# A change to a kernel

A Trainium2 kernel in raw Bass. Each change is traced through the code before it is run; then its result is given, and at the end why.

## The inputs

From the reference program:

~~~python
D_MODEL = 1024
BATCH = 1
SEQ = 256
DEPTH = 1
HEAD_DIM = 64
N_HEADS_MOBA = 8
N_HEADS_RWKV = 8
W_MOBA = N_HEADS_MOBA * HEAD_DIM
W_RWKV = N_HEADS_RWKV * HEAD_DIM
MOBA_BLOCK = 256
MOBA_TOPK = 3
Q_CHUNK = 32
NUM_BUCKETS = 32
MAX_DISTANCE = 1024
D_FF = 2816
DECAY_LORA = 64
AAA_LORA = 64
GATE_LORA = 160
RMS_EPS = 1e-6
GN_EPS = HEAD_DIM * 1e-5
IN_COLS = 3 * W_MOBA + 3 * W_RWKV + 2 * D_MODEL
kernel_name = "hybrid_moba_rwkv7_macaron"
_drawn_inputs = setup_inputs
def setup_inputs(seed: int = 0) -> dict:
    key = jax.random.key(seed)
    ks = iter(jax.random.split(key, 48))
    L, D = DEPTH, D_MODEL
    nrm = lambda shape, s: s * jax.random.normal(next(ks), shape, jnp.float32)
    uni = lambda shape, lo, hi: jax.random.uniform(next(ks), shape, jnp.float32, lo, hi)
    return {
        "x": jax.random.normal(next(ks), (BATCH, SEQ, D), jnp.float32),
        "rel_bias": nrm((NUM_BUCKETS, N_HEADS_MOBA), 0.1),
        "norm_ffn1": 1.0 + nrm((L, D), 0.05),
        "ffn1_gate": _dense(next(ks), (L, D, D_FF), D),
        "ffn1_up": _dense(next(ks), (L, D, D_FF), D),
        "ffn1_down": _dense(next(ks), (L, D_FF, D), D_FF),
        "norm_mix": 1.0 + nrm((L, D), 0.05),
        "w_in": _dense(next(ks), (L, D, IN_COLS), D),
        "mix_rkv": uni((L, 3, W_RWKV), 0.0, 1.0),
        "mix_wag": uni((L, 3, D), 0.0, 1.0),
        "w_lora_a": _dense(next(ks), (L, D, DECAY_LORA), D),
        "w_lora_b": _dense(next(ks), (L, DECAY_LORA, W_RWKV), DECAY_LORA, 0.1),
        "w0": uni((L, W_RWKV), -6.5, -1.5),
        "a_lora_a": _dense(next(ks), (L, D, AAA_LORA), D),
        "a_lora_b": _dense(next(ks), (L, AAA_LORA, W_RWKV), AAA_LORA, 0.1),
        "a0": nrm((L, W_RWKV), 0.1),
        "g_lora_a": _dense(next(ks), (L, D, GATE_LORA), D),
        "g_lora_b": _dense(next(ks), (L, GATE_LORA, W_RWKV), GATE_LORA),
        "k_k": 0.85 + nrm((L, W_RWKV), 0.05),
        "k_a": 1.0 + nrm((L, W_RWKV), 0.05),
        "r_k": nrm((L, N_HEADS_RWKV, HEAD_DIM), 0.1),
        "ln_x_w": 1.0 + nrm((L, W_RWKV), 0.05),
        "ln_x_b": nrm((L, W_RWKV), 0.02),
        "proj_a": _dense(next(ks), (L, W_MOBA, D), W_MOBA),
        "proj_b": _dense(next(ks), (L, W_RWKV, D), W_RWKV),
        "w_out": _dense(next(ks), (L, D, D), D),
        "norm_ffn2": 1.0 + nrm((L, D), 0.05),
        "ffn2_gate": _dense(next(ks), (L, D, D_FF), D),
        "ffn2_up": _dense(next(ks), (L, D, D_FF), D),
        "ffn2_down": _dense(next(ks), (L, D_FF, D), D_FF),
        "norm_final": 1.0 + nrm((D,), 0.05),
    }
def setup_inputs(seed=0):
    import zlib
    import numpy as np
    out = dict(_drawn_inputs(seed))
    spreads = {}
    factors = {'rel_bias': 6.669,
     'w_lora_a': 8.0,
     'w_lora_b': 8.0,
     'a_lora_a': 4.762,
     'a_lora_b': 4.783,
     'a0': 4.563,
     'k_k': 5.559,
     'k_a': 3.994,
     'ln_x_w': 4.118,
     'ln_x_b': 8.0,
     'norm_ffn2': 2.935}
    for name, (base, spread) in spreads.items():
        noise = np.random.default_rng([zlib.crc32(name.encode()), seed]).standard_normal(out[name].shape)
        drawn = base * np.exp(spread * noise) if base else spread * noise
        out[name] = __import__('jax').numpy.asarray(drawn.astype(out[name].dtype))
    for name, factor in factors.items():
        out[name] = (out[name] * factor).astype(out[name].dtype)
    return out
~~~

## The kernel

This version passes the check below. Parts that the changes do not touch are left out, as marked.

~~~python
from contextlib import ExitStack
import concourse.bass as bass
from concourse import mybir
import numpy as np
F32 = mybir.dt.float32
F32R = mybir.dt.float32r
ALU = mybir.AluOpType
ACT = mybir.ActivationFunctionType
P = 128
T = 256
D = 1024
KD = D // P
# ... lines 13 to 28 left out
NDOWN = len(KS) * D // W
# ... lines 30 to 36 left out
N_PROJ = N_GATE + 2 * D // W
N_OUT = N_PROJ + D // W
N_FFN2 = N_OUT + D // W
# ... lines 40 to 42 left out
for _name, _cols in (("norm_ffn1", KD), ("norm_mix", KD), ("norm_ffn2", KD), ("norm_final", KD),
                     ("mix_wag", 3 * KD), ("mix_rkv", 3 * HT), ("w0", HT), ("a0", HT), ("k_k", HT),
                     ("k_a", HT), ("r_k", HT), ("ln_x_w", HT), ("ln_x_b", HT)):
    VECS[_name] = (sum(c for _, c in VECS.values()), _cols)
NVEC = sum(c for _, c in VECS.values())
CONSTS = ("ident", "mean_d", "head_sum", "head_mean")
C_EPS = 2 * P
C_FIRST = C_EPS + 2
CCOL = {name: i * P + (2 if i >= 2 else 0) for i, name in enumerate(CONSTS)}
CHUNK = ("sui", "centre", "low_a", "low_r", "g2", "lev2", "lev4", "lev8", "lev16", "lev32")
KCOL = {name: len(CONSTS) * P + 2 + i * C for i, name in enumerate(CHUNK)}
# ... lines 54 to 57 left out
C_ALL = C_NEG + 384
def shape_constants():
# ... lines 60 to 63 left out
    mats = {
        "ident": eye, "mean_d": np.full((P, P), 1.0 / D),
# ... lines 66 to 87 left out
x_in0 x_in1 w0_mid w0_in w1_in vec_in first_in const_in gain1_in gain1_T gain1_ready vecT x_T x_loaded vec_ready
# ... lines 89 to 106 left out
final_T final_copied final_copied_act out_stored
""".split()
def trunk(nc, A, consts, out):
    bias_dram = nc.dram_tensor("bias_rows", (H, 16, 384), F32, kind="Internal").ap()
    with ExitStack() as ctx:
        def sb(name, shape, dt=F32, scope=ctx):
            return scope.enter_context(nc.sbuf_tensor(name, shape, dt))
        sg = {n: ctx.enter_context(nc.semaphore(n)) for n in SIGNALS}
        w_landed = [ctx.enter_context(nc.semaphore(f"w_landed{i}")) for i in range(2)]
        two = [ctx.enter_context(nc.psum_tensor(f"two{i}", [P, 2, 512], F32)) for i in range(4)]
        bank = [two[i // 2][:, i % 2] for i in range(8)]
# ... lines 118 to 121 left out
        cst = sb("cst", [P, C_ALL])
# ... lines 123 to 128 left out
        def mat(name):
            return cst[:, CCOL[name]:CCOL[name] + P]
        def inner(name):
            return cst[:, KCOL[name]:KCOL[name] + C].unsqueeze(1).to_broadcast([P, 2 * HT, C])
        def inner4(name):
            return cst[:, KCOL[name]:KCOL[name] + C].unsqueeze(1).unsqueeze(1).to_broadcast([P, 2, HT, C])
# ... lines 135 to 140 left out
        ident = mat("ident")
# ... lines 142 to 144 left out
        with ExitStack() as sc:
# ... lines 146 to 153 left out
            out_tok = sb("out_tok", [P, 2, D], scope=sc)
            x_tok = sb("x_tok", [P, 2, D], scope=sc)
            raw3 = h_f
            raw2 = out_tok[:].rearrange("p a d -> p (a d)").rearrange("p (c w) -> p c w", c=KD)
# ... lines 158 to 160 left out
        with ExitStack() as mix:
# ... lines 162 to 195 left out
            with ExitStack() as sc:
# ... lines 197 to 200 left out
                flat = out_tok[:].rearrange("p a d -> p (a d)")
# ... lines 202 to 216 left out
                bias = mb("bias", [P, H, T], scope=sc)
                lg = mb("lg", [P, 2, 3 * P], scope=sc)
                pt = mb("pt", [P, 2, 3 * P], scope=sc)
                stat = mb("stat", [P, H, 8], scope=sc)
                qk = mb("qk", [P, 2 * HT, T], scope=sc)
                va = AXX[:].rearrange("p a J j t -> p a (J j t)")[:, 2:4]
            with ExitStack() as sc:
                NA = mb("NA", [P, 2, 2, HT, C], scope=sc)
                KK = mb("KK", [P, 2, 2, HT, 2 * C], scope=sc)
                G = mb("G", [P, 2, 2, HT, C], scope=sc)
                state = mb("state", [P, 2, HT, C], scope=sc)
                gx = mb("gx", [P, HT, P], scope=sc)
                gs = mb("gs", [P, 2, 2 * H], scope=sc)
                BR = mb("BR", [P, 2, 2, 2, HT, C], scope=sc)
                RR, bct = BR[:, 0], BR[:, 1]
                kct = mb("kct", [P, 2, 2, HT, C], scope=sc)
                TT = vv[:].rearrange("p j t -> p (j t)").rearrange("p (J j s t) -> p s J j t", s=2, J=2, j=HT)
                TTs = vv[:].rearrange("p j t -> p (j t)").rearrange("p (J j a) -> p J j a", J=2, j=HT)
                IU = kkn[:].rearrange("p j t -> p (j t)").rearrange("p (s J j t) -> p s J j t", s=2, J=2, j=HT)
                ASa, ASx, rhf = TT, IU, G
            tokens_scope.close()
            with ExitStack() as sc:
                ybhi = mb("ybhi", [P, HT, T], F32R, scope=sc)
                yblo = mb("yblo", [P, HT, T], F32R, scope=sc)
                pa = mb("pa", [P, 2, 2, T], scope=sc)
                mg = mb("mg", [P, KD, T], scope=sc)
                mhi = mb("mhi", [P, KD, T], F32R, scope=sc)
                mlo = mb("mlo", [P, KD, T], F32R, scope=sc)
# ... lines 245 to 252 stand in the diff
                  A["ffn2_gate"][0].rearrange("(c p) f -> p c f", p=P)]
        up_w = [A["ffn1_up"][0].rearrange("(c p) f -> p c f", p=P),
                A["ffn2_up"][0].rearrange("(c p) f -> p c f", p=P)]
        down_w = [A["ffn1_down"][0].rearrange("(c p) f -> p c f", p=P),
                  A["ffn2_down"][0].rearrange("(c p) f -> p c f", p=P)]
        w_in = A["w_in"][0].rearrange("(c p) f -> p c f", p=P)
        proj_w = [A["proj_a"][0].rearrange("(c p) f -> p c f", p=P),
                  A["proj_b"][0].rearrange("(c p) f -> p c f", p=P)]
# ... lines 261 to 266 stand in the diff
            src = (src if len(src.shape) == 1 else src.rearrange(flat)).rearrange("(c p) -> c p", p=P)
            engine.dma_start(vec_rows[at:at + cols, :], src).then_inc(signal, 16)
        block = ctx.enter_context(nc.Block())
        @block.sync
        def _(sp):
            def load(n, half, slot, src, kts=KD, first=0):
                if not isinstance(n, int) or n >= 2:
# ... lines 274 to 280 stand in the diff
            for f, base, down in FFN:
                if f == 0:
                    sp.dma_start(raw[0][:, 0:2], gate_w[0][:, 0:2, 0:W]).then_inc(w_landed[0], 16)
                    sp.dma_start(raw[0][:, 2:4], gate_w[0][:, 2:4, 0:W]).then_inc(sg["w0_mid"], 16)
                    sp.wait_ge(sg["x_in0"], 16)
                    sp.dma_start(raw[0][:, 4:KD], gate_w[0][:, 4:KD, 0:W]).then_inc(sg["w0_in"], 16)
                    sp.wait_ge(sg["x_in1"], 16)
                    sp.dma_start(raw[1][:, 0:4], up_w[0][:, 0:4, 0:W]).then_inc(sg["w1_in"], 16)
                    sp.wait_ge(w_landed[0], 16)
                    sp.dma_start(raw[1][:, 4:KD], up_w[0][:, 4:KD, 0:W]).then_inc(w_landed[1], 16)
                    sp.dma_start(raw2, gate_w[0][:, :, W:2 * W]).then_inc(w_landed[0], 16)
                    sp.dma_start(cst[:, C_FIRST:C_ALL], consts[:, C_FIRST:C_ALL]).then_inc(sg["const_in"], 16)
                    for name in list(VECS)[1:]:
                        vector_rows(sp, name, sg["vec_in"])
                    sp.dma_start(rel[:], A["rel_bias"]).then_inc(sg["vec_in"], 16)
                    sp.wait_ge(w_landed[1], 16)
                    sp.dma_start(raw3[:], up_w[0][:, :, W:2 * W]).then_inc(w_landed[1], 16)
                    sp.wait_ge(sg["lo_ready"], 1)
                    sp.wait_ge(w_landed[0], 32)
                    sp.dma_start(raw[0][:], gate_w[0][:, :, 2 * W:3 * W]).then_inc(w_landed[0], 16)
                    sp.wait_ge(sg["lo_ready"], 2)
                    sp.wait_ge(w_landed[1], 32)
                    sp.dma_start(raw[1][:], up_w[0][:, :, 2 * W:3 * W]).then_inc(w_landed[1], 16)
                else:
                    load(base, base // 2, 0, gate_w[f][:, :, 0:W])
                    load(base + 1, base // 2, 1, up_w[f][:, :, 0:W])
                with sp.Fori(1 if f else 3, NG) as i:
                    load(2 * i + base, None, 0, gate_w[f][:, :, bass.ts(i, W)])
                    load(2 * i + base + 1, None, 1, up_w[f][:, :, bass.ts(i, W)])
                with sp.Fori(0, D // W // 2) as jp:
                    for t in range(6):
                        k0 = sum(KS[:t % 3])
                        load(6 * jp + (down + t), None, t % 2,
                             down_w[f][:, k0:k0 + KS[t % 3], bass.ds(jp * (2 * W) + (t // 3) * W, W)], KS[t % 3])
                if f == 0:
                    with sp.Fori(0, 3 * WM // W // 2) as i:
                        for s in range(2):
                            load(2 * i + N_RKV + s, None, s,
                                 w_in[:, :, bass.ds(i * (2 * W) + (3 * WM + s * W), W)])
                    with sp.Fori(0, 3 * WM // W // 2) as i:
                        for s in range(2):
                            load(2 * i + N_QK + s, None, s, w_in[:, :, bass.ds(i * (2 * W) + s * W, W)])
                    with sp.Fori(0, 2 * D // W // 2) as i:
                        for s in range(2):
                            load(2 * i + N_GATE + s, None, s,
                                 w_in[:, :, bass.ds(i * (2 * W) + (6 * WM + s * W), W)])
                    for c in range(D // W):
                        s, cols = c % 2, slice(c * W, (c + 1) * W)
                        if c < 2:
                            sp.wait_ge(sg["lo_ready"], N_PROJ + c - 1)
                        else:
                            sp.wait_ge(sg["pa_lo"], c - 1)
                        sp.dma_start(raw[s][:, 0:HT], proj_w[0][:, :, cols]).then_inc(sg[f"pa_in{s}"], 16)
                        if c >= 2:
                            sp.wait_ge(sg["lo_ready"], N_PROJ + c - 1)
                        sp.dma_start(raw[s][:, HT:2 * HT], proj_w[1][:, :, cols]).then_inc(w_landed[s], 16)
                    with sp.Fori(0, D // W // 2) as i:
# ... lines 338 to 349 stand in the diff
        def _(pool):
            lora_a = [A[name][0].rearrange("(c p) n -> p c n", p=P) for name in ("w_lora_a", "a_lora_a", "g_lora_a")]
            pool.wait_ge(sg["first_in"], 16)
            for a in range(0, P, 32):
                for h in range(2):
                    one_hot = ident[a:a + 32, a + 16 * h:a + 16 * h + 1].to_broadcast([32, HD])
                    nc.gpsimd.tensor_copy(pick[a:a + 32, h * HD:(h + 1) * HD], one_hot).then_inc(sg["pick_ready"], 1)
            pool.wait_ge(sg["pick_ready"], 8)
            pool.wait_ge(sg["multiplied"], 1)
            nc.gpsimd.memset(lora_whi[:, :, 4 * P + 64:5 * P].bitcast(F32), 0.0).then_inc(sg["pads_zero"], 1)
            nc.gpsimd.memset(lora_wlo[:, :, 4 * P + 64:5 * P].bitcast(F32), 0.0).then_inc(sg["pads_zero"], 1)
            pool.wait_ge(sg["multiplied"], 3)
            pool.dma_start(s_wa[:, :, 0:DL], lora_a[0]).then_inc(sg["lora_a_in"], 16)
            pool.wait_ge(sg["multiplied"], 4)
            pool.dma_start(s_wa[:, :, DL:P], lora_a[1]).then_inc(sg["lora_a_in"], 16)
            for half in range(2):
                ks_ = slice(4 * half, 4 * half + 4)
                pool.wait_ge(sg["multiplied"], 5 + half)
                pool.dma_start(s_g[:, ks_], lora_a[2][:, ks_]).then_inc(sg["lora_a_in"], 16)
            pool.wait_ge(sg["multiplied"], 7)
            pool.wait_ge(sg["bias_row_sb"], 1)
            pool.dma_start(bias_dram, bias_sb[:].unsqueeze(1).to_broadcast([H, 16, 384])).then_inc(sg["bias_out"], 16)
            pool.wait_ge(sg["vec_ready"], 1)
            pool.wait_ge(sg["lora_a_in"], 64)
            for c in range(KD):
                nc.gpsimd.tensor_scalar(m_wa[:, c, 0:DL], s_wa[:, c, 0:DL], v("mix_wag", c), None,
                                        ALU.mult).then_inc(sg["lora_mix"], 1)
                nc.gpsimd.tensor_scalar(m_wa[:, c, DL:P], s_wa[:, c, DL:P], v("mix_wag", KD + c), None,
                                        ALU.mult).then_inc(sg["lora_mix"], 1)
# ... lines 379 to 421 left out
            for J in range(2):
                pool.wait_ge(sg["kk_raw"], 2 * J + 2)
                both = cst[:, KCOL["low_a"]:KCOL["low_a"] + 2 * C].unsqueeze(1).to_broadcast([P, 2 * HT, 2 * C])
# ... lines 425 to 450 left out
        def _(act):
# ... lines 452 to 471 left out
            def rms_root(q, cols=slice(0, T)):
                act.wait_ge(sg["mean_sq"], q)
                nc.scalar.activation(rstd[:, cols], bank[4][:, cols], ACT.Sqrt,
                                     bias=cst[:, C_EPS:C_EPS + 1]).then_inc(sg["rms_ready"], 1)
            def h_hi(q, j, dst):
# ... lines 477 to 483 left out
                for m in range(2):
                    src = x[:, 2 * j + m] if q else bank[X_BANKS[j]][:, m * T:(m + 1) * T]
                    last = nc.scalar.activation(dst[:, 2 * j + m], src, ACT.Identity, scale=v(GAINS[q], 2 * j + m))
# ... lines 487 to 498 left out
            def ffn(f, base, down):
                g0 = NG * f
                def body(i, nexts):
# ... lines 502 to 515 left out
                    nc.scalar.activation(hid_hi[:, bass.ds(i * 2, 2)], prod[:], ACT.Copy).then_inc(sg["hid_hi"], 1)
# ... lines 517 to 521 left out
                        lora_part_hi("mix", 24, slice(3 * P, 4 * P), m_g[1][:, :, 0:P], slice(4, KD))
                def nexts(i):
                    return [lambda s=s: hi(2 * i + (base + 2 + s), i + (base // 2 + 2), s) for s in range(2)]
                if f == 1:
                    rms_root(2)
                body(0, nexts(0) if f else [lambda: None, fourth_hi])
                if f == 0:
                    act.wait_ge(sg["vecT"], 1)
                    nc.scalar.activation(vec[:, KD:NVEC], bank[5][:, KD:NVEC], ACT.Copy).then_inc(sg["vec_ready"], 1)
                if f == 0:
                    for i in range(1, 8):
                        body(i, nexts(i))
                with act.Fori(1 if f else 8, NG - 1) as i:
                    body(i, nexts(i))
                body(NG - 1, [lambda s=s: hi(down + s, down // 2 + 1, s) for s in range(2)])
                if f == 0:
                    act.wait_ge(sg["vec_ready"], 1)
                for s in range(NDOWN):
                    if s == NDOWN - 1 and f == 0:
                        h_hi(1, 3, hhi_m)
                        square(1, 3)
                    if s + 2 < NDOWN:
                        hi(down + s + 2, (down + s + 2) // 2 + 1, s % 2, KS[(s + 2) % 3])
                    elif f == 0:
                        hi(down + s + 2, (down + s + 2) // 2 + 1, s % 2)
                    if s % 3 == 2 and s < NDOWN - 1 and f == 0:
                        h_hi(1, s // 3, hhi_m)
                        square(1, s // 3)
                    if s % 3 == 2 and s < NDOWN - 1 and f == 1:
# ... lines 551 to 556 stand in the diff
            act.wait_ge(sg["gain1_ready"], 1)
            for j in range(4):
                h_hi(0, j, hhi_f)
                first_hi(0, j)
            for j in range(4):
                act.wait_ge(sg[f"x_in{j // 2}"], 16)
                if j:
                    act.wait_ge(sg["first_norm"], j)
                nc.scalar.activation(prod[:].rearrange("p m t -> p (m t)"),
                                     x_tok[:, j % 2, j // 2 * (D // 2):(j // 2 + 1) * (D // 2)], ACT.Square,
                                     accum_out=tok[:, j:j + 1]).then_inc(sg["first_norm"], 1)
                if j < 3:
                    first_hi(1, j)
            act.wait_ge(sg["first_norm"], 5)
            nc.scalar.activation(tok[:, 6:8], tok[:, 4:6], ACT.Sqrt, bias=cst[:, C_EPS:C_EPS + 1],
                                 scale=1.0 / D).then_inc(sg["rms_ready"], 1)
            first_hi(1, 3)
            act.wait_ge(w_landed[0], 32)
            act.wait_ge(sg["multiplied"], 1)
            nc.scalar.activation(whi[0][:, 0:4], raw2[:, 0:4], ACT.Copy).then_inc(sg["first_hi"], 1)
            nc.scalar.activation(whi[0][:, 4:KD], raw2[:, 4:KD], ACT.Copy).then_inc(sg["hi_ready"], 1)
            act.wait_ge(sg["first_norm"], 8)
            nc.scalar.activation(rstd[:, 0:T], bank[4][:, 0:T], ACT.Copy).then_inc(sg["first_norm"], 1)
            nc.scalar.activation(idle[:, 0:1], idle[:, 0:1], ACT.Silu)
            ffn(0, N_FFN1, N_DOWN1)
            def weights_exp(h):
                act.wait_ge(sg["logits"], 2 * h + 2)
                for q, (lo_, hi_) in enumerate(((0, 2 * P), (2 * P, 3 * P))):
                    nc.scalar.activation(lg[:, h % 2, lo_:hi_], lg[:, h % 2, lo_:hi_], ACT.Exp,
# ... lines 586 to 690 left out
            def norm_root(J):
                act.wait_ge(sg["gvar"], J + 1)
                nc.scalar.activation(gs[:, J, 0:H], bank[NORM_BANKS[J]][:, 0:H], ACT.Sqrt,
                                     bias=cst[:, C_EPS + 1:C_EPS + 2]).then_inc(sg["gstd"], 1)
# ... lines 695 to 735 left out
            nc.scalar.activation(gs[:, 0, 0:2], cst[:, C_EPS:C_EPS + 2], ACT.Sqrt)
# ... lines 737 to 758 left out
            hi_half(2, 0)
            normed_hi(1)
            gate_sigmoid(6)
            gate_sigmoid(7)
            hi_half(3, 0)
            for c in range(4):
                if c < 2:
                    hi_half(c + 2, 1)
                if c >= 2:
                    hi_at(N_PROJ + c + 2)
                act.wait_ge(sg["merged"], c + 1)
                nc.scalar.activation(mhi[:, 2 * c:2 * c + 2], mg[:, 2 * c:2 * c + 2], ACT.Copy).then_inc(sg["m_hi"], 1)
            for c in range(3):
                hi_at(N_OUT + c + 2)
                h_hi(2, c, hhi_f)
                square(2, c)
            act.wait_ge(w_landed[1], 16 * landings(N_FFN2 + 1))
            act.wait_ge(sg["multiplied"], N_FFN2)
            nc.scalar.activation(whi[1][:, 0:4], raw[1][:, 0:4], ACT.Copy).then_inc(sg["first_hi"], 1)
            h_hi(2, 3, hhi_f)
            square(2, 3)
            nc.scalar.activation(whi[1][:, 4:KD], raw[1][:, 4:KD], ACT.Copy).then_inc(sg["hi_ready"], 1)
            ffn(1, N_FFN2, N_DOWN2)
            act.wait_ge(sg["x_ffn_odd"], 1)
            nc.scalar.activation(idle[:, 1:2], idle[:, 1:2], ACT.Sqrt)
            act.wait_ge(sg["x_ffn_even"], 1 + KD)
            nc.scalar.activation(prod[:, 0], x[:, KD - 2], ACT.Square).then_inc(sg["last_sq"], 1)
            act.wait_ge(sg["x_ffn_odd"], 1 + KD)
# ... lines 787 to 797 stand in the diff
            chain = [0]
            def link(ins):
                chain[0] += 1
                ins.then_inc(sg["dve_chain"], 1)
                dve.wait_ge(sg["dve_chain"], chain[0])
            def lo(n, slot, kts=KD):
                dve.wait_ge(sg["hi_ready"], n + 1)
                nc.vector.tensor_tensor(wlo[slot][:, 0:kts], raw[slot][:, 0:kts],
                                        whi[slot][:, 0:kts].bitcast(F32), ALU.subtract).then_inc(sg["lo_ready"], 1)
            def first_lo(n, i):
                if i == 3:
                    dve.wait_ge(sg["hi_ready"], n + 1)
                else:
                    dve.wait_ge(sg["first_hi"], 3 * n + i + 1)
                ks_ = slice(2 * i, 2 * i + 2)
                nc.vector.tensor_tensor(wlo[n][:, ks_], raw[n][:, ks_], whi[n][:, ks_].bitcast(F32), ALU.subtract)\
                    .then_inc(sg["lo_ready"] if i == 3 else sg["first_lo"], 1)
            def gained_lo(q, j):
                dve.wait_ge(sg["hhi_ready"], 4 * q + j + 1)
                hh, hl = (hhi_m, hlo_m) if q == 1 else (hhi_f, hlo_f)
                for m in range(2):
                    src = x[:, 2 * j + m] if q else bank[X_BANKS[j]][:, m * T:(m + 1) * T]
                    last = nc.vector.scalar_tensor_tensor(out=hl[:, 2 * j + m], in0=src, scalar=v(GAINS[q], 2 * j + m),
                                                          in1=hh[:, 2 * j + m].bitcast(F32), op0=ALU.mult,
                                                          op1=ALU.subtract)
                last.then_inc(sg["hlo_ready"], 1)
            def square_sum(q, c):
                dve.wait_ge(sg["sq_one"], 3 * (q - 1) + c)
                dve.wait_ge(sg["sq_sum"], 5 * q - 5 + c)
# ... lines 827 to 844 left out
            def ffn(f, base, down, third_lo=None):
                g0 = NG * f
                def body(i, nexts):
# ... lines 848 to 877 left out
                    nc.vector.tensor_tensor(hid_lo[:, bass.ds(i * 2, 2)], prod[:],
                                            hid_hi[:, bass.ds(i * 2, 2)].bitcast(F32),
# ... lines 880 to 902 left out
                if f == 0:
                    for i in range(1, 9):
                        body(i, nexts(i))
                        if i == 1:
                            dve.wait_ge(sg["bias_row"], 1)
                            nc.vector.tensor_tensor(bias_sb[:], bank[6][0:H, 0:384], cst[0:H, C_NEG:C_NEG + 384],
# ... lines 909 to 914 left out
                for s in range(NDOWN):
# ... lines 916 to 922 left out
                    if s % 3 == 1:
                        for m in range(2):
                            if m == 0:
                                dve.wait_ge(sg["down_first"], j + f * (D // W) + 1)
# ... lines 927 to 931 left out
                            if f == 1:
                                dve.wait_ge((sg["x_ffn_even"], sg["x_ffn_odd"])[m], j + f * (D // W) + 2)
# ... lines 934 to 959 left out
            for j in range(2):
                nc.vector.tensor_scalar(prod[:, 0, j * P:(j + 1) * P], ident, tok[:, 6 + j:7 + j], float(D),
# ... lines 962 to 1015 left out
            def logits(i):
# ... lines 1017 to 1021 left out
                for q, (at, keys) in enumerate(((0, 2 * P), (2 * P, P))):
# ... lines 1023 to 1036 left out
            for c in range(12):
# ... lines 1038 to 1076 left out
                if c == 8:
# ... lines 1078 to 1080 left out
                    for b in range(2):
                        bs = slice(64 * b, 64 * b + 64)
                        eye = cst[bs, C_SUI:C_SUI + C].unsqueeze(1).to_broadcast([64, HT, C])
# ... lines 1084 to 1267 left out
                    lo_half(c + 2, 1)
                if c == 2:
                    lo(N_PROJ + c + 2, c % 2)
                elif c == 3:
                    dve.wait_ge(sg["hi_ready"], N_PROJ + c + 3)
                    nc.vector.tensor_tensor(wlo[1][:, 0:4], raw[1][:, 0:4], whi[1][:, 0:4].bitcast(F32), ALU.subtract)
                dve.wait_ge(sg["m_hi"], c + 1)
                nc.vector.tensor_tensor(mlo[:, 2 * c:2 * c + 2], mg[:, 2 * c:2 * c + 2],
                                        mhi[:, 2 * c:2 * c + 2].bitcast(F32), ALU.subtract).then_inc(sg["m_lo"], 1)
            nc.vector.tensor_tensor(wlo[1][:, 4:KD], raw[1][:, 4:KD], whi[1][:, 4:KD].bitcast(F32), ALU.subtract)\
                .then_inc(sg["lo_ready"], 1)
            for c in range(4):
                dve.wait_ge(sg["multiplied"], N_OUT + c + 1)
                nc.vector.tensor_tensor(x[:, 2 * c:2 * c + 2], x[:, 2 * c:2 * c + 2], bank2(4 + c % 2),
                                        ALU.add).then_inc(sg["x_mix"], 1)
                dve.wait_ge(sg["x_mix"], c + 1)
                if c < 3:
                    lo(N_OUT + c + 2, c % 2)
                    gained_lo(2, c)
                    if c:
                        square_sum(2, c)
            dve.wait_ge(sg["first_hi"], 8)
            nc.vector.tensor_tensor(wlo[1][:, 0:4], raw[1][:, 0:4], whi[1][:, 0:4].bitcast(F32), ALU.subtract)\
                .then_inc(sg["first_lo"], 1)
            gained_lo(2, 3)
            square_sum(2, 3)
            halves_sum(9)
            dve.wait_ge(sg["hi_ready"], N_FFN2 + 2)
            nc.vector.tensor_tensor(wlo[1][:, 4:KD], raw[1][:, 4:KD], whi[1][:, 4:KD].bitcast(F32), ALU.subtract)\
# ... lines 1297 to 1305 stand in the diff
            mm = nc.tensor.matmul
            def part(dst, lhsT, rhs, start=False):
                return mm(dst, lhsT, rhs, start=start, stop=True, skip_group_check=True)
            def three(dst, slot, k_, cols, xh, xl, start, stop):
                mm(dst, whi[slot][:, k_, cols], xl, start=start, stop=False)
                mm(dst, wlo[slot][:, k_, cols], xh, start=False, stop=False)
                return mm(dst, whi[slot][:, k_, cols], xh, start=False, stop=stop)
            def strip(j):
                return slice(32 * j, 32 * j + 32)
            def mean_square(q):
                pe.wait_ge(sg["sq_sum"], 5 * q)
                if q == 1:
                    for j in range(2):
                        part(bank[4][:, T + j:T + j + 1], sqsum[:, 0, j * P:(j + 1) * P], mat("mean_d")[:, 0:1], j == 0)
                for j in range(4):
                    last = part(bank[4][strip(j), 0:T], mat("mean_d")[:, strip(j)], sqsum[:, 0], q != 1)
                last.then_inc(sg["mean_sq"], 1)
            def columns(dst, slot, hh, hl, q=None, ks=range(KD)):
                for m in range(2):
                    if q is not None and m == 1:
                        mean_square(q)
                    for c in ks:
                        if q is not None and m == 0 and c % 2 == 0:
                            pe.wait_ge(sg["hlo_ready"], 4 * q + c // 2 + 1)
                        last = three(dst[:, m * T:(m + 1) * T], slot, c, slice(m * P, (m + 1) * P),
                                     hh[:, c], hl[:, c], c == ks[0], c == ks[-1])
                return last
            def late_pair(dst, slot, hh, hl, signal, first):
# ... lines 1334 to 1341 left out
                            last = part(dst[:, m * T:(m + 1) * T], whi[slot][:, c, cols], hh[:, c])
                return last
            def first_chunk(n):
                s = n % 2
                for pair in range(4):
                    pe.wait_ge(sg["hlo_ready"], pair + 1)
                    if pair == (2 if n == 2 else 3):
                        pe.wait_ge(sg["lo_ready"], n + 1)
                    elif pair < 3:
                        pe.wait_ge(sg["first_lo"], 7 if n == 2 else 3 * n + pair + 1)
                    if n == 2 and pair == 0:
                        pe.wait_ge(sg["gate_taken"], 1)
                    if n == 1 and pair == 3:
                        pe.wait_ge(sg["first_norm"], 7)
                        for j in range(2):
                            last = part(bank[4][:, j * P:(j + 1) * P], mat("mean_d"), prod[:, 0, j * P:(j + 1) * P], j == 0)
                        last.then_inc(sg["first_norm"], 1)
                    for m in range(2):
                        for c in (2 * pair, 2 * pair + 1):
                            dst, cols = bank[s][:, m * T:(m + 1) * T], slice(m * P, (m + 1) * P)
                            part(dst, whi[s][:, c, cols], hlo_f[:, c], m + c == 0)
                            part(dst, wlo[s][:, c, cols], hhi_f[:, c])
                            last = part(dst, whi[s][:, c, cols], hhi_f[:, c])
                last.then_inc(sg["multiplied"], 1)
            def ffn(f, base, down, q):
                g0 = NG * f
                def chunk(i, s, q_=None, led=False):
                    pe.wait_ge(sg["lo_ready"], 2 * i + (base + 1 + s))
                    if not isinstance(i, int) or i + g0 > 0:
# ... lines 1371 to 1377 stand in the diff
                    first_chunk(1)
                    first_chunk(2)
                    pe.wait_ge(sg["vec_in"], 16 * len(VECS))
                    pe.wait_ge(sg["gain1_ready"], 1)
                    nc.tensor.transpose(bank[5][:, 0:NVEC], vec_rows[:], ident[0:NVEC, 0:NVEC]).then_inc(sg["vecT"], 1)
                    pe.wait_ge(sg["const_in"], 16)
                    pe.wait_ge(sg["x_loaded"], 4)
                    mm(bank[6][0:H, 0:384], rel[:], cst[0:NB, C_HOT:C_HOT + 384], start=True, stop=True)\
                        .then_inc(sg["bias_row"], 1)
                    chunk(1, 1, led=True)
                else:
                    pe.wait_ge(sg["lo_ready"], base + 1)
                    pe.wait_ge(sg["gate_taken"], g0)
                    late_pair(bank[0], 0, hhi_f, hlo_f, "hlo_ready", 4 * q + 1).then_inc(sg["multiplied"], 1)
                    pe.wait_ge(sg["first_lo"], 8)
                    pe.wait_ge(sg["up_taken"], g0)
                    mean_square(q)
                    for m in range(2):
                        for c in range(KD):
                            if m == 0 and c == 4:
                                pe.wait_ge(sg["lo_ready"], base + 2)
                            last = three(bank[1][:, m * T:(m + 1) * T], 1, c, slice(m * P, (m + 1) * P),
                                         hhi_f[:, c], hlo_f[:, c], c == 0, c == KD - 1)
                    last.then_inc(sg["multiplied"], 1)
                with pe.Fori(1 if f else 2, NG) as i:
                    chunk(i, 0)
                    chunk(i, 1)
                with pe.Fori(0, D // W // 2) as jp:
                    for t in range(6):
# ... lines 1407 to 1410 left out
                        for m in range(2):
                            if part_ == 0:
                                pe.wait_ge((sg["x_ffn_even"], sg["x_ffn_odd"])[m], 2 * jp + (f * (D // W) + half + 1))
# ... lines 1414 to 1425 left out
            pe.wait_ge(sg["first_in"], 16)
# ... lines 1427 to 1476 left out
            for b in range(2):
                last = part(bank[7][64 * b:64 * b + 64, T:2 * T], cst[0:2 * (GL - P), C_FOLD:C_HOT], sum_e[:, 0:T], True)
# ... lines 1479 to 1485 left out
            def head_sums(dst, src):
                for j in range(HT):
                    last = part(dst[strip(j), 0:T], mat("head_sum")[:, HD - 16:HD + 16], src[:, j], True)
                return last
            def spread(b, src):
                for j in range(HT):
                    last = part(bank[b + j][:], pick[strip(j)], src[strip(j)].rearrange("p s t -> p (s t)"), True)
# ... lines 1493 to 1504 left out
            for j in range(HT):
                last = part(bank[2 + j][:, 0:T], lgB1[strip(j)], tg1[strip(j)])
# ... lines 1507 to 1581 left out
            def gate_part(count):
                for _ in range(count):
                    c, piece = 16 + gate_pieces[0] // 16, gate_pieces[0] % 16
                    gate_pieces[0] += 1
                    m, k_, s = piece // KD, piece % KD, c % 2
                    if piece == 0:
# ... lines 1588 to 1592 left out
                    if piece == 15:
                        last.then_inc(sg["multiplied"], 1)
            def two_blocks(dst, src, J, j, rows):
                at = (J * HT + j) * C
                return nc.tensor.transpose(dst[:, at:at + C], src, cst[rows, C_SUI:C_SUI + C])
            def centred():
                for J, j, par, c, cols in cells():
                    last = part(spot((3, 5)[par], c ^ par, J, j), vv[halves(par), j, cols],
                                cst[halves(par), KCOL["centre"]:KCOL["centre"] + C], J + j == 0)
# ... lines 1602 to 1632 left out
            def norm_var(J):
                pe.wait_ge(sg["sq_even"], J + 1)
                pe.wait_ge(sg["sq_odd"], 2 * J + 2)
                for j in range(HT):
                    last = part(bank[NORM_BANKS[J]][:, 2 * j:2 * j + 2], tmp[:, j, J * P:(J + 1) * P],
                                mat("head_mean")[:, 0:P:HD], j == 0)
# ... lines 1639 to 1777 left out
                    for b in range(2):
                        last = part(y_spot(q % 2 ^ b, b, q // 2, j), start_of(q, b, j), rhf[halves(b), q % 2 ^ b, q // 2, j])
                last.then_inc(sg["y_done"], 1)
            pe.wait_ge(sg["rh_ready"], 4)
            y_inside(0)
            state_product(2)
            y_state(1)
            gate_part(2)
            assert gate_pieces[0] == 64
            pe.wait_ge(sg["rh_ready"], 6)
            y_inside(1)
            y_state(2)
            pe.wait_ge(sg["st_ready"], 4)
            norm_var(0)
            y_state(3)
            def proj_a(c, m):
                if m == 0:
                    pe.wait_ge(sg["pa_lo"], c + 1)
                if m == 0 and c >= 2:
                    pe.wait_ge(sg["pa_taken"], c - 1)
                s = c % 2
                for j in range(HT):
                    last = three(bank[PROJ_BANKS[s][0]][:, m * T:(m + 1) * T], s, j, slice(m * P, (m + 1) * P),
                                 yahi[:, j], yalo[:, j], j == 0, j == HT - 1)
                if m == 1:
                    last.then_inc(sg["proj_a"], 1)
            pe.wait_ge(sg["mix_taken"], 19)
            proj_a(0, 0)
            norm_spread(0)
# ... lines 1807 to 1812 stand in the diff
            pe.wait_ge(sg["mix_taken"], 20)
            for c in range(4):
                s = c % 2
                if c >= 2:
                    proj_a(c, 0)
                    proj_a(c, 1)
                pe.wait_ge(sg["lo_ready"], N_PROJ + c + 1)
                if c >= 2:
                    pe.wait_ge(sg["merged"], c - 1)
                for m in range(2):
                    for j in range(HT):
                        if c + m == 0 and j == 2:
                            pe.wait_ge(sg["yb_lo"], 4)
                        last = three(bank[PROJ_BANKS[s][1]][:, m * T:(m + 1) * T], s, HT + j, slice(m * P, (m + 1) * P),
                                     ybhi[:, j], yblo[:, j], j == 0, j == HT - 1)
                last.then_inc(sg["multiplied"], 1)
            for c in range(4):
                pe.wait_ge(sg["lo_ready"], N_OUT + c + 1)
                if c >= 2:
                    pe.wait_ge(sg["x_mix"], c - 1)
                if c == 0:
                    late_pair(bank[4], 0, mhi, mlo, "m_lo", 1).then_inc(sg["multiplied"], 1)
                    continue
                for m in range(2):
                    for k_ in range(KD):
                        last = three(bank[4 + c % 2][:, m * T:(m + 1) * T], c % 2, k_, slice(m * P, (m + 1) * P),
                                     mhi[:, k_], mlo[:, k_], k_ == 0, k_ == KD - 1)
                last.then_inc(sg["multiplied"], 1)
# ... lines 1841 to 1850 stand in the diff
                    last = part(bank[4][:, T + j:T + j + 1], total[:, j * P:(j + 1) * P], mat("mean_d")[:, 0:1],
                                first and j == 0)
                return last
            final(0)
            final(1)
            pe.wait_ge(sg["sq_sum"], 15)
            final_square(sqsum[:, 0], True)
            pe.wait_ge(sg["last_sq"], 2)
            final_square(prod[:, 1]).then_inc(sg["mean_sq"], 1)
            for c in range(2, KD):
                final(c)
_INS = ("x", "rel_bias", "norm_ffn1", "ffn1_gate", "ffn1_up", "ffn1_down", "norm_mix", "w_in", "mix_rkv",
        "mix_wag", "w_lora_a", "w_lora_b", "w0", "a_lora_a", "a_lora_b", "a0", "g_lora_a", "g_lora_b", "k_k",
        "k_a", "r_k", "ln_x_w", "ln_x_b", "proj_a", "proj_b", "w_out", "norm_ffn2", "ffn2_gate", "ffn2_up",
        "ffn2_down", "norm_final")
def kernel(**inputs):
    import concourse.bacc as bacc
    from concourse.bass_utils import run_bass_kernel_spmd
    nc = bacc.Bacc("TRN2", target_bir_lowering=False, num_devices=1)
    arrays, args = {}, {}
    for name in _INS:
        a = np.ascontiguousarray(inputs[name])
        arrays[f"in_{name}"] = a
        args[name] = nc.dram_tensor(f"in_{name}", a.shape, mybir.dt.from_np(a.dtype), kind="ExternalInput").ap()
    arrays["in_consts"] = shape_constants()
    consts = nc.dram_tensor("in_consts", (P, C_ALL), F32, kind="ExternalInput").ap()
    out = nc.dram_tensor("out_x", (1, T, D), F32, kind="ExternalOutput").ap()
    trunk(nc, args, consts, out)
    r = run_bass_kernel_spmd(nc, [arrays], core_ids=[0])
    return r.results[0]["out_x"]
~~~

## The check

Each version is built for the chip and then run in the instruction-level simulator with its race detector on. The run must end, and the outputs must be finite and agree with the reference within bounds. A version can fail by a data race, a semaphore race, a deadlock, NaN or inf, wrong values, a read of memory that it has not written, or a refusal by the build. The simulator fills memory that was never written with NaN and refuses most reads of bytes that still belong to an earlier tile.

## Change 1, to the kernel above

~~~diff
--- before.py
+++ after.py
@@ -245,8 +245,9 @@
         NORM_BANKS = (2, 3)
         Y_BANKS = (0, 4)
         PROJ_BANKS = ((6, 7), (0, 1))
-        FINAL = ((0, 1), (5, 6))
         X_BANKS = (2, 3, 6, 7)
+        PIECES = ((0, 2), (2, 4), (4, KD))
+        FINAL = ((0, 1), (5, 2), (6, 3))
         yy = r
         GAINS = ("norm_ffn1", "norm_mix", "norm_ffn2", "norm_final")
         gate_w = [A["ffn1_gate"][0].rearrange("(c p) f -> p c f", p=P),
@@ -261,6 +262,9 @@
         w_out = A["w_out"][0].rearrange("(c p) f -> p c f", p=P)
         FFN = ((0, N_FFN1, N_DOWN1), (1, N_FFN2, N_DOWN2))
         NG = FF // W
+        def piece(j, c0, c1):
+            g = PIECES.index((c0, c1))
+            return bank[FINAL[g][j]][:, 0:(c1 - c0) * P]
         def vector_rows(engine, name, signal):
             (at, cols), src = VECS[name], A[name]
             flat = {1: "d -> d", 2: "l d -> (l d)", 3: "l a d -> (l a d)"}[len(src.shape)]
@@ -274,7 +278,6 @@
                     sp.wait_ge(sg["lo_ready"], n - 1)
                 sp.dma_start(raw[slot][:, first:first + kts], src).then_inc(w_landed[slot], 16)
             xs = A["x"][0].rearrange("(j p) d -> p j d", p=P)
-            sp.dma_start(cst[:, 0:C_FIRST], consts[:, 0:C_FIRST]).then_inc(sg["first_in"], 16)
             for half in range(2):
                 ds = slice(half * D // 2, (half + 1) * D // 2)
                 sp.dma_start(x_tok[:, :, ds], xs[:, :, ds]).then_inc(sg[f"x_in{half}"], 16)
@@ -338,12 +341,12 @@
                         for s in range(2):
                             load(2 * i + N_OUT + s, None, s, w_out[:, :, bass.ds(i * (2 * W) + s * W, W)])
             os = out[0].rearrange("(j p) d -> p j d", p=P)
-            for g in range(2):
-                for j in range(2 - g):
+            for g, (c0, c1) in enumerate(PIECES):
+                for j in range(1 if c1 == KD else 2):
                     sp.wait_ge((sg["final_copied"], sg["final_copied_act"])[j], g + 1)
-                    ds = slice(g * D // 2, (g + 1) * D // 2)
+                    ds = slice(c0 * P, c1 * P)
                     sp.dma_start(os[:, j, ds], out_tok[:, j, ds]).then_inc(sg["out_stored"], 16)
-            sp.wait_ge(sg["out_stored"], 4 * 16)
+            sp.wait_ge(sg["out_stored"], 2 * len(PIECES) * 16)
         def landings(n):
             return n // 2 + 1
         @block.gpsimd
@@ -551,6 +554,7 @@
                         act.wait_ge(sg["x_ffn_even"], 2 + D // W + s // 3)
                         act.wait_ge(sg["x_ffn_odd"], 2 + D // W + s // 3)
                         square(3, s // 3)
+            act.dma_start(cst[:, 0:C_FIRST], consts[:, 0:C_FIRST]).then_inc(sg["first_in"], 16)
             vector_rows(act, "norm_ffn1", sg["gain1_in"])
             act.wait_ge(sg["x_ffn_odd"], 1)
             nc.scalar.activation(idle[:, 0:1], idle[:, 0:1], ACT.Sqrt)
@@ -787,11 +791,11 @@
             nc.scalar.activation(prod[:, 1], x[:, KD - 1], ACT.Square).then_inc(sg["last_sq"], 1)
             rms_root(3, slice(T, T + 2))
             act.wait_ge(sg["rstd_ready"], 4)
-            for g in range(2):
+            for g, (c0, c1) in enumerate(PIECES):
                 act.wait_ge(sg["final_T"], g + 1)
-                nc.scalar.activation(out_tok[:, 1, g * 512:(g + 1) * 512], bank[FINAL[g][1]][:], ACT.Identity,
+                nc.scalar.activation(out_tok[:, 1, c0 * P:c1 * P], piece(1, c0, c1), ACT.Identity,
                                      scale=rstd[:, T + 1:T + 2]).then_inc(sg["final_copied_act"], 1)
-            act.wait_ge(sg["final_copied_act"], 2)
+            act.wait_ge(sg["final_copied_act"], len(PIECES))
             act.dma_start(out[0].rearrange("(j p) d -> p j d", p=P)[:, 1, D // 2:], out_tok[:, 1, D // 2:]).then_inc(sg["out_stored"], 16)
         @block.vector
         def _(dve):
@@ -1297,9 +1301,9 @@
                 .then_inc(sg["lo_ready"], 1)
             ffn(1, N_FFN2, N_DOWN2)
             inverse_rms(3, slice(T, T + 2))
-            for g in range(2):
+            for g, (c0, c1) in enumerate(PIECES):
                 dve.wait_ge(sg["final_T"], g + 1)
-                nc.vector.tensor_scalar(out_tok[:, 0, g * 512:(g + 1) * 512], bank[FINAL[g][0]][:],
+                nc.vector.tensor_scalar(out_tok[:, 0, c0 * P:c1 * P], piece(0, c0, c1),
                                         rstd[:, T:T + 1], None, ALU.mult).then_inc(sg["final_copied"], 1)
         @block.tensor
         def _(pe):
@@ -1371,7 +1375,7 @@
                         pe.wait_ge((sg["gate_taken"], sg["up_taken"])[s], i + g0)
                     if led:
                         for j in range(4):
-                            part(bank[7][strip(j), 0:T], mat("mean_d")[:, strip(j)], x[:, 0], True)
+                            part(bank[7][strip(j), 0:P], mat("mean_d")[:, strip(j)], x[:, 0, 0:P], True)
                     columns(bank[s], s, hhi_f, hlo_f, q_).then_inc(sg["multiplied"], 1)
                 if f == 0:
                     first_chunk(0)
@@ -1807,6 +1811,8 @@
             norm_var(1)
             proj_a(0, 1)
             norm_spread(1)
+            for j in range(4):
+                part(bank[1][strip(j), 0:T], mat("mean_d")[:, strip(j)], x[:, 0], True)
             proj_a(1, 0)
             proj_a(1, 1)
             pe.wait_ge(sg["yb_lo"], 3)
@@ -1841,10 +1847,11 @@
             ffn(1, N_FFN2, N_DOWN2, 2)
             def final(c):
                 pe.wait_ge(sg["gained"], c + 1)
+                c0, c1 = [p for p in PIECES if p[0] <= c < p[1]][0]
                 for j in range(2):
-                    last = nc.tensor.transpose(bank[FINAL[c // 4][j]][:, c % 4 * P:(c % 4 + 1) * P],
+                    last = nc.tensor.transpose(piece(j, c0, c1)[:, (c - c0) * P:(c - c0 + 1) * P],
                                                h_f[:, c, j * P:(j + 1) * P], ident)
-                if c % 4 == 3:
+                if c + 1 == c1:
                     last.then_inc(sg["final_T"], 1)
             def final_square(total, first=False):
                 for j in range(2):
~~~

### Trace

1. Hunks in order.
 a. `FINAL` becomes three bank pairs (0,1), (5,2), (6,3); `PIECES` is new: columns 0:2, 2:4, 4:8 in units of 128.
 b. `piece(j, c0, c1)` is new and slices a bank.
 c. The SP load of `cst[:, 0:C_FIRST]` is removed (semaphore `first_in`).
 d. The output stores on SP run over `PIECES`; the last `out_stored` wait is now 2*3*16.
 e. The removed load reappears on ACT, before `vector_rows(act, "norm_ffn1", ...)`.
 f. The ACT final copy runs three times; its wait on `final_copied_act` becomes 3.
 g. The DVE final copy runs three times.
 h. The `led` matmuls write `bank[7][strip(j), 0:P]` from `x[:, 0, 0:P]` instead of T columns.
 i. Four new matmuls write `bank[1][strip(j), 0:T]` after `norm_spread(1)`.
 j. `final(c)` uses `piece` and signals at each piece's last chunk.

2. Shapes of the pieces. Piece 0 is 2*128 = 256 columns, piece 1 is 256, piece 2 is 4*128 = 512 fp32, a full 2 KiB bank. For c=0 the slice is 0:128 of bank 0 (j=0) and bank 1 (j=1); c=1 gives 128:256; c=3 gives 128:256 of banks 5 and 2; c=7 gives 384:512 of banks 6 and 3. The output slices are 0:256, 256:512 and 512:1024, which cover D once. `PIECES.index((c0, c1))` receives a tuple that is in the list. All outputs lie inside one bank.

3. Signals of the pieces. `if c + 1 == c1` fires at c=1, 3 and 7, so `final_T` reaches 3. ACT and DVE wait for 1, 2, 3 in turn. Each PE increment sits on the j=1 transpose, and the Trainium skill (TensorE) states that matmuls complete in program order, so it covers the j=0 transposes of that piece too. `final_copied` and `final_copied_act` each reach 3.

4. Stores. SP: g=0 stores j=0 and 1, g=1 stores j=0 and 1, g=2 has `c1 == KD` and stores j=0 only: five DMAs. ACT stores j=1 from `D // 2:`, which is 512:1024, exactly piece 2. Total 6*16 = 96, and the wait is 2*3*16 = 96. The former count was 3+1 = 4, matching the old 4*16. The only wait is at the full total, so which store contributes first does not matter. ACT waits for its own three copies, so the DMA reads finished bytes.

5. Are banks 2, 3, 5, 6 free when the final transposes reach them? The down projection may have used them. `final(0)` and `final(1)` touch only banks 0 and 1, as before. Then PE executes `pe.wait_ge(sg["last_sq"], 2)`. ACT raises `last_sq` to 1 after `act.wait_ge(sg["x_ffn_even"], 1 + KD)`, and to 2 after `x_ffn_odd` at 1+KD. All the residual updates out of the down banks are therefore finished before `final(2)`. The x_ffn counters are the release signals PE itself uses in the down loop. This closes for banks 5, 2, 6 and 3.

6. Does bank 4 collide? `final_square` writes `bank[4][:, T + j...]` and `rms_root(3)` reads it; no new piece uses bank 4. During the copies DVE reads 0, 5, 6 and ACT reads 1, 2, 3. PE writes 5 and 2 while 0 and 1 are read, then 6 and 3 while 5 and 2 may be read. With fresh banks for every piece, no reader shares a bank with a later writer.

7. Does a transpose clear something needed? The Trainium skill (PSUM) says a first matmul clears status bits over its bank and quadrants but leaves data. The two or four transposes of one piece in a bank write disjoint columns and nothing accumulates, so the data survive.

8. The moved constant load. Does anything rely on SP order? DMA completion is known only by semaphore; PE has `pe.wait_ge(sg["first_in"], 16)` and Pool has the same wait. ACT's first constant read in the printed code is the Sqrt bias after `first_norm` 5, and ACT has earlier waited for `gain1_ready`, downstream of the gain transpose. The increment is still 16 on the same semaphore, and no wait moved. The load lies ahead of every ACT wait in the main body, so ACT cannot block it. `C_FIRST:C_ALL` is loaded elsewhere and is disjoint.

9. Hunk h. PE waits `x_loaded` 4 before `chunk(1, 1, led=True)`; the write set and read set shrink inside the old ones. The result is a start write used only to keep PE busy. A reader of columns P:T of bank 7 would need later writes; `bank[7]` T:2T, which is written afterwards, has its own matmuls. Nothing printed reads the narrowed columns.

10. Hunk i, operands. `mean_d` is 128 rows by a 32-column strip, `x[:, 0]` is [128, 256], the output lies on 32 partitions: the form `mean_square` uses. `x` is not written between the first FFN and `x_mix`, which needs `multiplied` at N_OUT+1, produced by later PE work. The read is safe.

11. Hunk i, is bank 1 free? `PROJ_BANKS[1]` = (0, 1): the very next statement, `proj_a(1, 0)`, writes bank 0, and bank 1 is first overwritten by the c=1 second projection after `mix_taken` 20 and `yb_lo`. The new writes are thus earlier than the old first write. Could y still be read there? `Y_BANKS` names 0 and 4 as bases; if y spans a second bank each, banks 0 and 1 carry it together. `norm_var(1)` waits `sq_even` 2 and `sq_odd` 4, which depend on y, and bank 0 is already overwritten next with only `pa_lo` added. `yy = r` puts y in SBUF. The `mix_taken` 19 and 20 waits precede first writes of banks 6 and 7. The bodies of `norm_spread` and `y_spot` are left out, so whether the spread lands in bank 1 cannot be settled; no printed line places a live value there.

12. Does the new write disturb later results? The c=1 projection into bank 1 starts with j == 0 for each half m, so leftovers are overwritten. PE writes follow in order.

13. Weighing. Counts, shapes and bank releases of the final stage agree. The riskiest access is the early write of bank 1; `norm_var(1)`'s waits on the squares of y are the printed lines that bear on it, with `norm_spread` left out. The forecast is that the version passes, with a race on bank 1 as the remaining possibility.

Verdict before the run: it passes the check (chance of passing: 77 in 100).

### Result

The version passed the check. It also gave the right result on a Trainium2 chip.

## Why change 1 passed

A near version failed with a data race:

~~~text
PsumBankConflict: PSUM bank conflict (core 0): Activation READ(two0) and the earlier PE WRITE(two0) both use PSUM bank 1, partitions 0-31, and nothing orders them: the earlier instruction is PE instruction #5646 and engine Activation is only synchronized with PE instructions through #5642.
Prior Instruction I-5838 :  PE Matmult out=[dt.float32@two0_set+896:[[1024, 128], [1, 128]]] in=[dt.float32@cst_set:[[1986, 128], [1, 128]], dt.float32@h_f_set+896:[[2048, 128], [1, 128]]] start_tensor_calc=True stop_tensor_calc=True is_transpose=True tile_size=(128, 128) tile_position=(0, 0)  update:S[final_T]++1
[cut]
~~~

From that version to this one:

~~~diff
--- before.py
+++ after.py
@@ -246,7 +246,7 @@
         Y_BANKS = (0, 4)
         PROJ_BANKS = ((6, 7), (0, 1))
-        FINAL = ((0, 1), (5, 6))
         X_BANKS = (2, 3, 6, 7)
         PIECES = ((0, 2), (2, 4), (4, KD))
+        FINAL = ((0, 1), (5, 2), (6, 3))
         yy = r
         GAINS = ("norm_ffn1", "norm_mix", "norm_ffn2", "norm_final")
@@ -264,5 +264,6 @@
         NG = FF // W
         def piece(j, c0, c1):
-            return bank[FINAL[c0 // 4][j]][:, c0 % 4 * P:(c0 % 4 + c1 - c0) * P]
+            g = PIECES.index((c0, c1))
+            return bank[FINAL[g][j]][:, 0:(c1 - c0) * P]
         def vector_rows(engine, name, signal):
             (at, cols), src = VECS[name], A[name]
@@ -1847,8 +1848,9 @@
             def final(c):
                 pe.wait_ge(sg["gained"], c + 1)
+                c0, c1 = [p for p in PIECES if p[0] <= c < p[1]][0]
                 for j in range(2):
-                    last = nc.tensor.transpose(bank[FINAL[c // 4][j]][:, c % 4 * P:(c % 4 + 1) * P],
+                    last = nc.tensor.transpose(piece(j, c0, c1)[:, (c - c0) * P:(c - c0 + 1) * P],
                                                h_f[:, c, j * P:(j + 1) * P], ident)
-                if c + 1 in [c1 for _, c1 in PIECES]:
+                if c + 1 == c1:
                     last.then_inc(sg["final_T"], 1)
             def final_square(total, first=False):
~~~

The place most easily broken is the final output stage. PE transposes a later piece while ACT and DVE still copy an earlier one, because `final_T` now signals at c=1, 3 and 7 and `final(c)` does not wait for those copies. `FINAL = ((0, 1), (5, 2), (6, 3))` with `bank[FINAL[g][j]]` gives every piece its own bank for each j. A copy of piece 0 from bank 1 therefore meets PE writes only in banks 5 and 2, then 6 and 3.

The near version also signalled at c=1, but `FINAL[c0 // 4]` left pieces (0,2) and (2,4) both in banks 0 and 1. Its message names a PE transpose to `two0_set+896`. That is bank 1, column 384, from `h_f_set+896`, so c=3, j=1, and it carries `final_T`++1. ACT's read of bank 1 was ordered only through #5642, four PE instructions before #5646. The read is likely the piece-0 copy at columns 0:256, with #5642 the last `final_square` matmul, seen through `mean_sq`. The columns are disjoint, yet the message counts bank and partitions. The Trainium skill's PSUM page agrees: two engines in one bank and quadrant collide even at disjoint columns.

The added bank 1 matmuls after `norm_spread(1)` were a second risk. This run raised nothing there.

The trace in hindsight. Step 6 decided it: DVE reads banks 0, 5, 6, ACT reads 1, 2, 3, and PE never returns to a bank that an earlier piece's copy is reading. Step 5 supplied the release of the later banks through `last_sq` 2, though the bank numbers of the down projection are in left-out lines. Step 4's count holds: five SP stores and one ACT store, 6*16 = 96.

Step 11 rested on the left-out `norm_spread` and `y_spot`, and step 8 on the left-out readers of the constants. The simulator pass settles those orders for the simulator; the chip run shows a right result.

To carry over. When a PSUM result is split so that copies start earlier, check that PE's next piece goes to a different bank or quadrant from the one being copied, not merely to different columns, unless something, such as a wait, orders the two.
